# A change to a kernel

A Trainium2 kernel in Tile for eight cores. Each change is traced through the code before it is run; then its result is given, and at the end why.

## The inputs

From the reference program:

~~~python
D_MODEL = 1024
BATCH = 1
SEQ = 512
DEPTH = 1
HGRN_HEADS = 4
HGRN_HEAD_DIM = 128
HGRN_WIDTH = HGRN_HEADS * HGRN_HEAD_DIM
HGRN_CHUNK = 64
FOX_HEADS = 8
FOX_HEAD_DIM = 64
FOX_WIDTH = FOX_HEADS * FOX_HEAD_DIM
FOX_QBLOCK = 128
PEER_HEADS = 8
PEER_DK = 256
PEER_DK_HALF = PEER_DK // 2
N_KEYS = 128
N_EXPERTS = N_KEYS * N_KEYS
PEER_TOPK = 16
PEER_CHUNK = 128
RMS_EPS = 1e-6
_IN_SIZES = (HGRN_WIDTH, HGRN_WIDTH, HGRN_WIDTH, HGRN_WIDTH,
             FOX_WIDTH, FOX_WIDTH, FOX_WIDTH, FOX_HEADS,
             D_MODEL, D_MODEL)
IN_WIDTH = sum(_IN_SIZES)
IN_SPLITS = tuple(int(v) for v in np.cumsum(_IN_SIZES)[:-1])
kernel_name = "hgrn2_fox_gated_peer_block"
_drawn_inputs = setup_float32
def setup_float32(seed: int = 0) -> dict:
    key = jax.random.key(0)
    ks = jax.random.split(key, 16)
    f32 = jnp.float32
    nrm = lambda k, shape, s: jax.random.normal(k, shape, f32) * s
    return {
        "x": nrm(ks[0], (BATCH, SEQ, D_MODEL), 1.0),
        "norm_mix_w": 1.0 + nrm(ks[1], (DEPTH, D_MODEL), 0.02),
        "w_in": nrm(ks[2], (DEPTH, D_MODEL, IN_WIDTH), D_MODEL ** -0.5),
        "hgrn_lb_logits": nrm(ks[3], (DEPTH + 1, HGRN_WIDTH), 0.5),
        "hgrn_norm_w": 1.0 + nrm(ks[4], (DEPTH, HGRN_WIDTH), 0.02),
        "fox_f_bias": 2.0 + nrm(ks[5], (DEPTH, FOX_HEADS), 0.5),
        "w_branch_hgrn": nrm(ks[6], (DEPTH, HGRN_WIDTH, D_MODEL), HGRN_WIDTH ** -0.5),
        "w_branch_fox": nrm(ks[7], (DEPTH, FOX_WIDTH, D_MODEL), FOX_WIDTH ** -0.5),
        "w_out": nrm(ks[8], (DEPTH, D_MODEL, D_MODEL), D_MODEL ** -0.5),
        "norm_ffn_w": 1.0 + nrm(ks[9], (DEPTH, D_MODEL), 0.02),
        "peer_w_q": nrm(ks[10], (DEPTH, D_MODEL, PEER_HEADS * PEER_DK), D_MODEL ** -0.5),
        "peer_sub_keys": nrm(ks[11], (DEPTH, PEER_HEADS, 2, N_KEYS, PEER_DK_HALF), PEER_DK_HALF ** -0.5),
        "peer_u": nrm(ks[12], (DEPTH, N_EXPERTS, D_MODEL), D_MODEL ** -0.5),
        "peer_v": nrm(ks[13], (DEPTH, N_EXPERTS, D_MODEL), 0.5),
        "norm_final_w": 1.0 + nrm(ks[14], (D_MODEL,), 0.02),
    }
def setup_float32(seed=0):
    import zlib
    import numpy as np
    out = dict(_drawn_inputs(seed))
    spreads = {}
    factors = {'hgrn_norm_w': 3.012, 'norm_final_w': 2.874}
    for name, (base, spread) in spreads.items():
        noise = np.random.default_rng([zlib.crc32(name.encode()), seed]).standard_normal(out[name].shape)
        drawn = base * np.exp(spread * noise) if base else spread * noise
        out[name] = __import__('jax').numpy.asarray(drawn.astype(out[name].dtype))
    for name, factor in factors.items():
        out[name] = (out[name] * factor).astype(out[name].dtype)
    return out
def setup_inputs():
    return {k: jnp.asarray(v).astype(jnp.bfloat16) for k, v in setup_float32(0).items()}
~~~

## The kernel

This version passes the check below.

~~~python
import concourse.bass as bass
from concourse import mybir
from concourse.kernels.custom_comms.mesh import (
    tile_mesh_allgather_device,
    tile_mesh_alltoall_device,
    tile_mesh_einops_device,
    tile_mesh_reducescatter_device,
)
BF = mybir.dt.bfloat16
F32 = mybir.dt.float32
U32 = mybir.dt.uint32
A = mybir.AluOpType
AF = mybir.ActivationFunctionType
AX = mybir.AxisListType
RG = [list(range(8))]
ALL = ("core_a", "core_b", "hbm")
NQ = 4
def input_shard_spec():
    return {
        "hgrn_lb_logits": (None, ("core_a", "core_b")),
        "hgrn_norm_w": (None, ALL),
        "fox_f_bias": (None, ALL),
        "peer_w_q": (None, None, ALL),
        "peer_sub_keys": (None, ALL, None, None, None),
        "peer_u": (None, ALL, None),
        "peer_v": (None, ALL, None),
    }
def kernel(tc, ins, outs):
    nc = tc.nc
    V, S, G, PE, SP = nc.vector, nc.scalar, nc.gpsimd, nc.tensor, nc.sync
    pid = SP.partition_id()
    x = ins["x"]
    def after_dep(inst, before):
        tc.add_manual_dep(inst.ins, before.ins.name, mybir.DependencyInfo(mybir.DependencyClass.Sync, mybir.DependencyReason.DATA))
    w_in = ins["w_in"]
    with (
        tc.sbuf_pool(name="keep", bufs=1) as keep,
        tc.psum_pool(name="ps", bufs=1) as ps,
    ):
        def bank(dt=F32, tag="mx"):
            n = 512 if dt == F32 else 1024
            return ps.tile([128, n], dt, tag=tag, name=tag, bufs={"mx": 4, "ut": 2, "v": 2}[tag])
        ident = keep.tile([128, 128], BF, name="ident")
        G.memset(ident[:], 1.0)
        G.affine_select(ident[:], ident[:], pattern=[[-1, 128]], compare_op=A.is_equal, fill=0.0, base=0, channel_multiplier=1)
        epst = keep.tile([128, 1], F32, name="epst")
        V.memset(epst[:], 1e-6)
        mhalf = keep.tile([128, 4], F32, name="mhalf")
        V.memset(mhalf[:], -0.5)
        warm = keep.tile([128, 1], F32, name="warm")
        S.activation(warm[:], epst[:], AF.Silu)
        man = tc.manual_schedule(engines={V.engine})
        man.__enter__()
        peer_cm = tc.sbuf_pool(name="mixp", bufs=1)
        mp = peer_cm.__enter__()
        xt = [mp.tile([128, 1024], BF, name=f"x{i}", tag=f"x{i}") for i in range(4)]
        wn8 = mp.tile([8, 128], BF, name="wn8")
        for i in range(4):
            (SP if i % 2 == 0 else S).dma_start(out=xt[i][:], in_=x[0, 128 * i:128 * i + 128, :])
            if i == 1:
                S.dma_start(out=wn8[:], in_=ins["norm_mix_w"][0].rearrange("(k p) -> k p", k=8))
        wst = mp.tile([128, 8, 712], BF, name="wst")
        wv = mp.tile([128, 8, 192], BF, name="wv")
        def wcols(off, n):
            return w_in[0, :, bass.ds(off, n)].rearrange("(k p) c -> p k c", p=128)
        head = (pid // 2) * 128
        par = (pid % 2) * 64
        SP.dma_start(out=wst[:, :, 0:64], in_=wcols(pid * 64 + 2048, 64))
        SP.dma_start(out=wst[:, :, 64:128], in_=wcols(pid * 64 + 1536, 64))
        SP.dma_start(out=wst[:, :, 128:256], in_=wcols(head, 128))
        SP.dma_start(out=wst[:, :, 256:384], in_=wcols(head + 512, 128))
        SP.dma_start(out=wst[:, :, 384:448], in_=wcols(pid * 64 + 2560, 64))
        SP.dma_start(out=wst[:, :, 448:449], in_=wcols(pid + 3584, 1))
        SP.dma_start(out=wv[:, :, 0:64], in_=wcols(head + 1088 - par, 64))
        SP.dma_start(out=wv[:, :, 64:128], in_=wcols(pid * 64 + 1024, 64))
        SP.dma_start(out=wv[:, :, 128:192], in_=wcols(pid * 64 + 3072, 64))
        SP.dma_start(out=wst[:, :, 456:584], in_=wcols(pid * 128 + 3592, 128))
        SP.dma_start(out=wst[:, :, 584:712], in_=wcols(pid * 128 + 4616, 128))
        lbt = mp.tile([128, 2], BF, name="lbt")
        S.dma_start(out=lbt[:], in_=ins["hgrn_lb_logits"].rearrange("a c -> c a"))
        nwt = mp.tile([128, 1], BF, name="nwt")
        S.dma_start(out=nwt[64:128, :], in_=ins["hgrn_norm_w"].rearrange("a c -> c a"))
        fbt = mp.tile([128, 1], BF, name="fbt")
        S.dma_start(out=fbt[64:65, :], in_=ins["fox_f_bias"][:, :])
        wq = keep.tile([128, 8, 256], BF, name="wq")
        SP.dma_start(out=wq[:], in_=ins["peer_w_q"][0].rearrange("(k p) n -> p k n", p=128))
        keys = keep.tile([128, 2, 128], BF, name="keys")
        SP.dma_start(out=keys[:], in_=ins["peer_sub_keys"][0, 0].rearrange("a n d -> n a d"))
        ut = keep.tile([128, 8, 2048], BF, name="ut")
        us = []
        def load_u(es):
            for e in es:
                u = keep.tile([128, 1024], BF, tag="us", name="us", bufs=8)
                SP.dma_start(out=u[:], in_=ins["peer_u"][0, 128 * e:128 * e + 128, :])
                us.append(u)
        load_u(range(8))
        wab = mp.tile([128, 8, 1024], BF, name="wab")
        SP.dma_start(out=wab[0:64], in_=ins["w_branch_fox"][0].rearrange("(s p) n -> p s n", p=64))
        SP.dma_start(out=wab[64:128], in_=ins["w_branch_hgrn"][0].rearrange("(s p) n -> p s n", p=64))
        wout = mp.tile([128, 8, 1024], BF, name="wout")
        SP.dma_start(out=wout[:], in_=ins["w_out"][0].rearrange("(k p) n -> p k n", p=128))
        xown = mp.tile([64, 1024], BF, name="xown")
        for q in range(NQ):
            SP.dma_start(out=xown[q::4, :], in_=x[0, bass.ds(pid * 64 + 16 * q, 16), :])
        wfb = mp.tile([64, 1024], BF, name="wfb")
        SP.dma_start(out=wfb[:], in_=ins["norm_ffn_w"][0:1, :].partition_broadcast(64))
        load_u(range(8, 16))
        xT = mp.tile([128, 8, 512], BF, name="xT")
        ssq = mp.tile([128, 4], F32, name="ssq")
        rst = mp.tile([128, 4], F32, name="rst")
        junk = mp.tile([128, 1024], BF, name="junk")
        identf = mp.tile([128, 128], F32, name="identf")
        ones = mp.tile([128, 512], BF, name="ones")
        V.memset(ones[:], 1.0)
        fmask = mp.tile([128, 128], BF, name="fmask")
        V.memset(fmask[:], 0.0)
        hmask = mp.tile([128, 32], F32, name="hmask")
        V.memset(hmask[:], 1.0)
        vblk = mp.tile([128, 4, 4, 128], BF, name="vblk")
        V.memset(vblk[:], 0.0)
        V.tensor_copy(identf[:], ident[:])
        onef = mp.tile([128, 128], F32, name="onef")
        V.memset(onef[:], 1.0)
        pwn = bank(BF, "ut")
        PE.transpose(pwn[:, 0:8], wn8[:], ident[0:8, 0:8])
        wcol = mp.tile([128, 8], BF, name="wcol")
        V.tensor_copy(wcol[:], pwn[:, 0:8])
        pts = []
        for i in range(4):
            S.activation(junk[:], xt[i][:], AF.Square, accum_out=ssq[:, i:i + 1])
            pt = bank(BF)
            for k in range(8):
                PE.transpose(pt[:, 128 * k:128 * k + 128], xt[i][:, 128 * k:128 * k + 128], ident[:])
            V.tensor_tensor(xT[:, :, 128 * i:128 * i + 128], pt[:].rearrange("p (k t) -> p k t", k=8), wcol[:].unsqueeze(2).to_broadcast([128, 8, 128]), op=A.mult)
        prb = bank(F32, "ut")
        dg = mp.tile([128, 4, 128], F32, name="dg", tag="thf")
        V.tensor_scalar(rst[:], ssq[:], 1.0 / 1024, 1e-6, op0=A.mult, op1=A.add)
        G.tensor_tensor(rst[:], rst[:], mhalf[:], op=A.pow)
        for i in range(4):
            V.tensor_scalar(dg[:, i, :], identf[:], rst[:, i:i + 1], None, op0=A.mult)
            PE.matmul(prb[:, 128 * i:128 * i + 128], lhsT=onef[:], rhs=dg[:, i, :], start=True, stop=True)
        rbc = mp.tile([128, 512], F32, name="rbc")
        S.copy(rbc[:], prb[:])
        for j in range(4):
            G.affine_select(hmask[32 * j:32 * j + 32, :], hmask[32 * j:32 * j + 32, :], pattern=[[1, 32]], compare_op=A.is_ge, fill=0.0, base=0, channel_multiplier=-1)
        G.affine_select(fmask[:], fmask[:], pattern=[[-1, 128]], compare_op=A.is_ge, fill=-1e30, base=0, channel_multiplier=1)
        stb = mp.tile([128, 4, 128], BF, name="stb")
        G.memset(stb[:], 0.0)
        def proj(lo, n):
            p = bank()
            for k in range(8):
                PE.matmul(p[0:n, :], lhsT=wst[:, k, lo:lo + n], rhs=xT[:, k, :], start=(k == 0), stop=(k == 7))
            return p
        lb = mp.tile([128, 4], F32, name="lb")
        V.tensor_tensor(lb[:, 0:1], lbt[:, 0:1], lbt[:, 1:2], op=A.subtract)
        S.activation(lb[:, 1:2], lb[:, 0:1], AF.Tanh, scale=0.5)
        V.tensor_scalar(lb[:, 2:3], lb[:, 1:2], 0.25, 0.75, op0=A.mult, op1=A.add)
        V.tensor_scalar(lb[:, 3:4], lb[:, 1:2], -0.25, 0.25, op0=A.mult, op1=A.add)
        lbA, lbB = lb[:, 2:3], lb[:, 3:4]
        nlbB = mp.tile([128, 1], F32, name="nlbB")
        V.tensor_scalar(nlbB[:], lbB, -1.0, None, op0=A.mult)
        man.__exit__(None, None, None)
        def rs(out, p, lo=0, hi=128, **kw):
            return V.tensor_tensor(out, p[lo:hi, :], rbc[lo:hi, :], op=A.mult)
        pqg = proj(0, 128)
        fq = mp.tile([64, 512], BF, name="fq")
        V.scalar_tensor_tensor(fq[:], pqg[0:64, :], 0.125, rbc[0:64, :], op0=A.mult, op1=A.mult)
        sgz = mp.tile([128, 512], F32, name="sgz", tag="sc", bufs=2)
        rs(sgz[64:128, :], pqg, 64, 128)
        sg = mp.tile([128, 512], BF, name="sg")
        S.activation(sg[64:128, :].rearrange("p (s t q) -> p s q t", s=8, q=4), sgz[64:128, :].rearrange("p (s q t) -> p s q t", s=8, q=4), AF.Silu)
        pq = proj(128, 128)
        sqz = mp.tile([128, 512], F32, name="sqz", tag="sc", bufs=2)
        rs(sqz[:], pq)
        sq = mp.tile([128, 512], BF, name="sq")
        S.activation(sq[:], sqz[:], AF.Silu)
        pf = proj(256, 128)
        thf = mp.tile([128, 512], F32, name="thf", tag="thf")
        rs(thf[:], pf)
        last_silu = S.activation(thf[:], thf[:], AF.Tanh, scale=0.5)
        kk = mp.tile([128, 512], BF, name="kk")
        V.tensor_scalar(kk[:], thf[:], nlbB[:], lbB, op0=A.mult, op1=A.add)
        pk = proj(384, 65)
        fk = mp.tile([64, 512], BF, name="fk")
        rs(fk[:], pk, 0, 64)
        zf = mp.tile([128, 4, 512], F32, name="zf")
        rs(zf[64:65, 0, :], pk, 64, 65)
        V.tensor_scalar(zf[64:65, 0, :], zf[64:65, 0, :], fbt[64:65, :], None, op0=A.add)
        vh = mp.tile([128, 4, 128], BF, name="vh")
        vf = mp.tile([128, 4, 64], BF, name="vf")
        for i2 in range(2):
            pv = bank()
            for i in (2 * i2, 2 * i2 + 1):
                o = 192 * (i % 2)
                for k in range(8):
                    PE.matmul(pv[:, o:o + 192], lhsT=xT[:, k, 128 * i:128 * i + 128], rhs=wv[:, k, :], start=(k == 0), stop=(k == 7))
            for i in (2 * i2, 2 * i2 + 1):
                o = 192 * (i % 2)
                S.mul(vh[:, i, :], pv[:, o:o + 128], rst[:, i:i + 1])
                V.tensor_scalar(vf[:, i, :], pv[:, o + 128:o + 192], rst[:, i:i + 1], None, op0=A.mult)
        for j in range(4):
            G.tensor_copy(vblk[32 * j:32 * j + 32, :, j, :], vh[32 * j:32 * j + 32, :, :])
        gab = mp.tile([128, 8, 2, 64], BF, name="gab")
        for g in range(2):
            pg = proj(456 + 128 * g, 128)
            V.tensor_tensor(gab[:, :, g, :].rearrange("p s (t q) -> p s q t", q=4), pg[:].rearrange("p (s q t) -> p s q t", s=8, q=4), rbc[:].rearrange("p (s q t) -> p s q t", s=8, q=4), op=A.mult)
        gr = mp.tile([128, 8, 2, 64], BF, name="gr")
        tile_mesh_alltoall_device(tc, gr[:].rearrange("p s g t -> p s (g t)"), gab[:].rearrange("p s g t -> p s (g t)"), replica_groups=RG)
        lf = mp.tile([128, 512], F32, name="lf", tag="x0")
        i0 = S.activation(lf[:], thf[:], AF.Ln, bias=lbA, scale=lbB)
        L = mp.tile([128, 16, 32], F32, name="L", tag="x1")
        V.tensor_tensor_scan(L[:].rearrange("p c t -> p (c t)"), ones[:], lf[:], 0.0, op0=A.mult, op1=A.add)
        Lr = mp.tile([128, 16, 32], F32, name="Lr", tag="x2")
        V.tensor_tensor(Lr[:], L[:], L[:, :, 15:16].to_broadcast([128, 16, 32]), op=A.subtract)
        Lr2 = Lr[:].rearrange("p c t -> p (c t)")
        eq = mp.tile([128, 512], BF, name="eq")
        S.activation(eq[:], Lr2, AF.Exp)
        ek = mp.tile([128, 512], BF, name="ek")
        S.activation(ek[:], Lr2, AF.Exp, scale=-1.0)
        qd = mp.tile([128, 512], BF, name="qd")
        V.tensor_tensor(qd[:], sq[:], eq[:], op=A.mult)
        kd = mp.tile([128, 512], BF, name="kd")
        V.tensor_tensor(kd[:], kk[:], ek[:], op=A.mult)
        Fc = mp.tile([128, 15], F32, name="Fc")
        V.tensor_tensor(Fc[:].unsqueeze(2), L[:, 1:16, 15:16], L[:, 0:15, 15:16], op=A.subtract)
        S.activation(Fc[:], Fc[:], AF.Exp)
        ptk = bank(BF)
        for i in range(4):
            PE.transpose(ptk[:, 128 * i:128 * i + 128], kd[:, 128 * i:128 * i + 128], ident[:])
        kdn = mp.tile([128, 512], BF, name="kdn")
        V.tensor_copy(kdn[:], ptk[:, 0:512])
        psc = bank()
        for i in range(4):
            PE.matmul(psc[:, 128 * i:128 * i + 128], lhsT=kd[:, 128 * i:128 * i + 128], rhs=qd[:, 128 * i:128 * i + 128], start=True, stop=True)
        psc3 = psc[:].rearrange("p (i t) -> p i t", i=4)
        for j in range(4):
            r = slice(32 * j, 32 * j + 32)
            V.tensor_tensor(stb[r, :, 32 * j:32 * j + 32], psc3[r, :, 32 * j:32 * j + 32], hmask[r, :].unsqueeze(1).to_broadcast([32, 4, 32]), op=A.mult)
        Q = [None] * 16
        R = [None] * 16
        for i in range(4):
            pkv = bank()
            PE.matmul(pkv[:], lhsT=kdn[:, 128 * i:128 * i + 128], rhs=vblk[:, i].rearrange("p j v -> p (j v)"), start=True, stop=True)
            for j in range(4):
                c = 4 * i + j
                if c == 15:
                    break
                Q[c] = mp.tile([128, 128], F32, tag="Q", name="Q", bufs=3)
                if c == 0:
                    V.tensor_copy(Q[c][:], pkv[:, 0:128])
                else:
                    V.scalar_tensor_tensor(Q[c][:], Q[c - 1][:], Fc[:, c - 1:c], pkv[:, 128 * j:128 * j + 128], op0=A.mult, op1=A.add)
                R[c + 1] = mp.tile([128, 128], BF, tag="R", name="R", bufs=15)
                S.mul(R[c + 1][:], Q[c][:], Fc[:, c:c + 1])
        po = bank()
        for i in range(4):
            PE.matmul(po[:, 128 * i:128 * i + 128], lhsT=vh[:, i, :], rhs=stb[:, i, :], start=True, stop=False)
            for j in range(4):
                c = 4 * i + j
                if c:
                    PE.matmul(po[:, 32 * c:32 * c + 32], lhsT=R[c][:], rhs=qd[:, 32 * c:32 * c + 32], start=False, stop=(j == 3))
        osq = mp.tile([128, 512], BF, name="osq")
        S.activation(osq[:], po[:], AF.Square)
        pss = bank()
        PE.matmul(pss[:], lhsT=ones[:, 0:128], rhs=osq[:], start=True, stop=True)
        orr = mp.tile([128, 512], F32, name="orr")
        S.activation(orr[64:128], pss[64:128, :], AF.Ln, bias=epst[64:128, :], scale=1.0 / 128)
        S.activation(orr[64:128], orr[64:128], AF.Exp, scale=-0.5)
        ab = mp.tile([128, 8, 64], BF, name="ab")
        ab4 = ab[:].rearrange("p s (t q) -> p s q t", q=4)
        def perm(ap):
            return ap.rearrange("p (s q t) -> p s q t", s=8, q=4)
        ot = mp.tile([128, 512], F32, name="ot")
        V.tensor_tensor(ot[64:128].rearrange("p (s t q) -> p s q t", s=8, q=4), perm(po[64:128, :]), perm(orr[64:128]), op=A.mult)
        V.scalar_tensor_tensor(ab[64:128].rearrange("p s t -> p (s t)"), ot[64:128], nwt[64:128, :], sg[64:128, :], op0=A.mult, op1=A.mult)
        z = zf[64:65]
        V.tensor_scalar(z[:, 1, :], z[:, 0, :], -1.0, None, op0=A.mult)
        V.tensor_tensor(z[:, 1, :], z[:, 0, :], z[:, 1, :], op=A.max)
        i1 = S.activation(z[:, 1, :], z[:, 1, :], AF.Exp, scale=-1.0)
        after_dep(i1, last_silu)
        S.activation(z[:, 1, :], z[:, 1, :], AF.Ln, bias=1.0)
        V.scalar_tensor_tensor(z[:, 2, :], z[:, 0, :], 0.0, z[:, 1, :], op0=A.min, op1=A.subtract)
        V.tensor_tensor_scan(z[:, 3, :], ones[64:65, :], z[:, 2, :], 0.0, op0=A.mult, op1=A.add)
        pcb = bank(F32, "v")
        PE.matmul(pcb[:], lhsT=onef[64:65, :], rhs=z[:, 3, :], start=True, stop=True)
        cb = mp.tile([128, 512], F32, name="cb", tag="x3")
        S.copy(cb[:], pcb[:])
        mxs = mp.tile([128, 12], F32, name="mxs")
        PT = mp.tile([128, 4, 4, 128], BF, name="PT")
        for i in range(4):
            n = 128 * (i + 1)
            pS = bank(F32, "v")
            PE.matmul(pS[:, 0:n], lhsT=fq[:, 128 * i:n], rhs=fk[:, 0:n], start=True, stop=False)
            PE.matmul(pS[:, n - 128:n], lhsT=ident[:], rhs=fmask[:], start=False, stop=True)
            sc = mp.tile([128, 512], F32, tag="sc", name="sc", bufs=2)
            V.tensor_tensor(sc[:, 0:n], pS[:, 0:n], cb[:, 0:n], op=A.subtract)
            V.tensor_reduce(mxs[:, i:i + 1], sc[:, 0:n], axis=AX.X, op=A.max, negate=True)
            P = mp.tile([128, 512], BF, tag="P", name="P", bufs=2)
            S.activation(P[:, 0:n], sc[:, 0:n], AF.Exp, bias=mxs[:, i:i + 1], accum_out=mxs[:, 4 + i:5 + i])
            V.reciprocal(mxs[:, 8 + i:9 + i], mxs[:, 4 + i:5 + i])
            V.tensor_scalar(P[:, 0:n], P[:, 0:n], mxs[:, 8 + i:9 + i], None, op0=A.mult)
            ptp = bank(BF, "v")
            for j in range(i + 1):
                PE.transpose(ptp[:, 128 * j:128 * j + 128], P[:, 128 * j:128 * j + 128], ident[:])
            V.tensor_copy(PT[:, 0:i + 1, i, :], ptp[:, 0:n].rearrange("p (j t) -> p j t", t=128))
        pob = bank(F32, "v")
        for j in range(4):
            PE.matmul(pob[0:64, 128 * j:512], lhsT=vf[:, j, :], rhs=PT[:, j, j:4, :].rearrange("p i t -> p (i t)"), start=(j == 0), stop=(j == 3))
        S.copy(ab4[0:64], perm(pob[0:64, :]))
        rab = mp.tile([128, 8, 64], BF, name="rab")
        tile_mesh_alltoall_device(tc, rab[:], ab[:], replica_groups=RG)
        pa, pb = bank(), bank()
        for k in range(8):
            for s in range(8):
                PE.matmul(pa[:, 64 * k:64 * k + 64], lhsT=wab[64:128, s, 128 * k:128 * k + 128], rhs=rab[64:128, s, :], start=(s == 0), stop=(s == 7))
            for s in range(8):
                PE.matmul(pb[:, 64 * k:64 * k + 64], lhsT=wab[0:64, s, 128 * k:128 * k + 128], rhs=rab[0:64, s, :], start=(s == 0), stop=(s == 7))
        S.activation(gr[:], gr[:], AF.Tanh, scale=0.5)
        m1 = mp.tile([128, 8, 64], BF, name="m1")
        m2 = mp.tile([128, 8, 64], BF, name="m2")
        for hh in range(2):
            ks = slice(4 * hh, 4 * hh + 4)
            cs = slice(256 * hh, 256 * hh + 256)
            V.scalar_tensor_tensor(m1[:, ks, :], gr[:, ks, 0, :], 1.0, pa[:, cs].rearrange("p (k t) -> p k t", k=4), op0=A.add, op1=A.mult)
            V.scalar_tensor_tensor(m2[:, ks, :], gr[:, ks, 1, :], 1.0, pb[:, cs].rearrange("p (k t) -> p k t", k=4), op0=A.add, op1=A.mult)
            V.tensor_tensor(m1[:, ks, :], m1[:, ks, :], m2[:, ks, :], op=A.add)
        h2 = keep.tile([64, 1024], F32, name="h2")
        ph = [bank(), bank()]
        for hh in range(2):
            for k in range(8):
                PE.matmul(ph[hh][0:64, :], lhsT=m1[:, k, :], rhs=wout[:, k, 512 * hh:512 * hh + 512], start=(k == 0), stop=(k == 7))
            V.scalar_tensor_tensor(h2[:, 512 * hh:512 * hh + 512], ph[hh][0:64, :], 0.5, xown[:, 512 * hh:512 * hh + 512], op0=A.mult, op1=A.add)
        st2 = keep.tile([64, 4], F32, name="st2")
        S.activation(junk[0:64, :], h2[:], AF.Square, accum_out=st2[:, 0:1])
        V.tensor_scalar(st2[:, 1:2], st2[:, 0:1], 1.0 / 1024, 1e-6, op0=A.mult, op1=A.add)
        G.tensor_tensor(st2[:, 1:2], st2[:, 1:2], mhalf[0:64, 0:1], op=A.pow)
        h2d = nc.dram_tensor("h2d", [NQ, 16, 1024], F32)
        h2c = [keep.tile([128, 128], F32, name=f"h2c{q}") for q in range(NQ)]
        xn2 = mp.tile([64, 1024], BF, name="xn2")
        V.scalar_tensor_tensor(xn2[:], h2[:], st2[:, 1:2], wfb[:], op0=A.mult, op1=A.mult)
        pt2 = bank(BF)
        for k in range(8):
            PE.transpose(pt2[:, 64 * k:64 * k + 64], xn2[:, 128 * k:128 * k + 128], ident[0:64, 0:64])
        x2s = mp.tile([128, 512], BF, name="x2s")
        V.tensor_copy(x2s[:], pt2[:, 0:512])
        x2 = keep.tile([128, 8, 512], BF, name="x2")
        tile_mesh_allgather_device(tc, x2[:].rearrange("p k (r t) -> p k r t", r=8), x2s[:].rearrange("p (k t) -> p k t", k=8), "R p k t -> S p k R t", replica_groups=RG)
        ptq = [bank(BF, "ut"), bank(BF, "ut")]
        wqT = keep.tile([128, 2, 1024], BF, name="wqT")
        for p in range(2):
            for k in range(8):
                PE.transpose(ptq[p][:, 128 * k:128 * k + 128], wq[:, k, 128 * p:128 * p + 128], ident[:])
            S.copy(wqT[:, p, :], ptq[p][:])
        pkT = bank(BF, "ut")
        keyT = keep.tile([128, 2, 128], BF, name="keyT")
        for p in range(2):
            PE.transpose(pkT[:, 128 * p:128 * p + 128], keys[:, p, :], ident[:])
        V.tensor_copy(keyT[:].rearrange("p a n -> p (a n)"), pkT[:, 0:256])
        wsc = keep.tile([128, 8, 256], BF, name="wsc")
        for k2 in range(4):
            pw = bank(F32, "ut")
            for kk2 in range(2):
                k = 2 * k2 + kk2
                for p in range(2):
                    PE.matmul(pw[:, 256 * kk2 + 128 * p:256 * kk2 + 128 * p + 128], lhsT=wqT[:, p, 128 * k:128 * k + 128], rhs=keyT[:, p, :], start=True, stop=True)
            S.copy(wsc[:, 2 * k2:2 * k2 + 2, :].rearrange("p k n -> p (k n)"), pw[:])
        for e in range(16):
            pu = bank(BF, "ut")
            for k in range(8):
                PE.transpose(pu[:, 128 * k:128 * k + 128], us[e][:, 128 * k:128 * k + 128], ident[:])
            pu3 = pu[:].rearrange("p (k n) -> p k n", k=8)
            V.tensor_copy(ut[:, 0:4, 128 * e:128 * e + 128], pu3[:, 0:4, :])
            S.copy(ut[:, 4:8, 128 * e:128 * e + 128], pu3[:, 4:8, :])
        peer_cm.__exit__(None, None, None)
        with tc.sbuf_pool(name="peer", bufs=1, reuse_waits="tile") as pp:
            iot = pp.tile([128, 128, 16], BF, name="iot")
            G.iota(iot[:], pattern=[[1, 128], [0, 16]], base=0, channel_multiplier=0, allow_small_or_imprecise_dtypes=True)
            iob = pp.tile([128, 16], F32, name="iob")
            G.iota(iob[:], pattern=[[1, 16]], base=0, channel_multiplier=0, allow_small_or_imprecise_dtypes=True)
            s0a = pp.tile([128, NQ, 256], F32, name="s0a")
            for q2 in range(2):
                pss2 = bank()
                for q in (2 * q2, 2 * q2 + 1):
                    for k in range(8):
                        mm = PE.matmul(pss2[:, 256 * (q % 2):256 * (q % 2) + 256], lhsT=x2[:, k, q::4], rhs=wsc[:, k, :], start=(k == 0), stop=(k == 7))
                        first_mm = mm if q + k == 0 else first_mm
                    S.copy(s0a[:, q, :], pss2[:, 256 * (q % 2):256 * (q % 2) + 256])
            vt = pp.tile([128, 16, 1024], BF, name="vt")
            for q in range(NQ):
                d = SP.dma_start(out=h2d[q], in_=h2[q::4, :])
                after_dep(d, first_mm)
            for q in range(NQ):
                S.dma_start(out=h2c[q][:], in_=h2d[q].rearrange("t (b n) -> (t b) n", b=8))
            cidx = [None] * NQ
            def topk(q):
                s0 = s0a[:, q].rearrange("p (a n) -> p a n", a=2)
                s1 = pp.tile([128, 2, 128], F32, tag="s1", name="s1", bufs=1)
                vv = pp.tile([128, 2, 16], F32, tag="vv", name="vv", bufs=2)
                ix = pp.tile([128, 2, 16], U32, tag="ix", name="ix", bufs=2)
                two = range(2)
                for p in two:
                    V.max(vv[:, p, 0:8], s0[:, p, :])
                for p in two:
                    V.match_replace(s1[:, p, :], vv[:, p, 0:8], s0[:, p, :], -3e38)
                for p in two:
                    V.max(vv[:, p, 8:16], s1[:, p, :])
                for p in two:
                    V.max_index(ix[:, p, 0:8], vv[:, p, 0:8], s0[:, p, :])
                ca = pp.tile([128, 16, 16], F32, tag="ca", name="ca", bufs=1)
                V.tensor_tensor(ca[:], vv[:, 0, :].unsqueeze(2).to_broadcast([128, 16, 16]), vv[:, 1:2, :].to_broadcast([128, 16, 16]), op=A.add)
                for p in two:
                    V.max_index(ix[:, p, 8:16], vv[:, p, 8:16], s1[:, p, :])
                ixf = pp.tile([128, 2, 16], BF, tag="ixf", name="ixf", bufs=2)
                ca2 = ca[:].rearrange("p a b -> p (a b)")
                cb2 = pp.tile([128, 256], F32, tag="cb2", name="cb2", bufs=1)
                tv = pp.tile([128, 16], F32, tag="tv", name="tv", bufs=2)
                ti = pp.tile([128, 16], U32, tag="ti", name="ti", bufs=2)
                gt = pp.tile([128, 3, 16], F32, tag="gt", name="gt", bufs=2)
                gs = pp.tile([128, 2], F32, tag="gs", name="gs", bufs=2)
                V.max(tv[:, 0:8], ca2)
                V.tensor_copy(ixf[:], ix[:])
                V.match_replace(cb2[:], tv[:, 0:8], ca2, -3e38)
                V.max_index(ti[:, 0:8], tv[:, 0:8], ca2)
                V.max(tv[:, 8:16], cb2[:])
                jk = pp.tile([128, 2, 16], U32, tag="jk", name="jk", bufs=2)
                V.max_index(ti[:, 8:16], tv[:, 8:16], cb2[:])
                V.tensor_scalar(gt[:, 0, :], tv[:], tv[:, 0:1], None, op0=A.subtract)
                S.activation(gt[:, 0, :], gt[:, 0, :], AF.Tanh, scale=0.5)
                V.tensor_scalar(jk[:, 0, :], ti[:], 4, None, op0=A.logical_shift_right)
                V.tensor_scalar(jk[:, 1, :], ti[:], 15, None, op0=A.bitwise_and)
                eqt = pp.tile([128, 2, 16, 16], BF, tag="eqt", name="eqt", bufs=1)
                co = pp.tile([128, 3, 16], BF, tag="co", name="co", bufs=2)
                V.tensor_tensor(eqt[:], jk[:].unsqueeze(3).to_broadcast([128, 2, 16, 16]), iob[:].unsqueeze(1).unsqueeze(1).to_broadcast([128, 2, 16, 16]), op=A.is_equal)
                V.tensor_scalar(gt[:, 1, :], gt[:, 0, :], -1.0, 1.0, op0=A.mult, op1=A.add)
                V.tensor_tensor(eqt[:], eqt[:], ixf[:].unsqueeze(2).to_broadcast([128, 2, 16, 16]), op=A.mult)
                V.reciprocal(gt[:, 1, :], gt[:, 1, :])
                with nc.allow_low_precision(reason="exact small integers, one nonzero term each"):
                    V.tensor_reduce(co[:, 0:2, :], eqt[:], axis=AX.X, op=A.add)
                V.scalar_tensor_tensor(gt[:, 2, :], gt[:, 0, :], 1.0, gt[:, 1, :], op0=A.add, op1=A.mult)
                V.tensor_reduce(gs[:, 0:1], gt[:, 2, :], axis=AX.X, op=A.add)
                V.reciprocal(gs[:, 1:2], gs[:, 0:1])
                V.tensor_scalar(co[:, 2, :], gt[:, 2, :], gs[:, 1:2], None, op0=A.mult)
                rc = pp.tile([16, 8, 48], BF, tag="rc", name="rc", bufs=2)
                tile_mesh_einops_device(tc, rc[:], co[:].rearrange("p a b -> p (a b)"), rearrange="R (S i) c -> S i R c", replica_groups=RG, stream="idx")
                cidx[q] = rc
            grt = [None] * NQ
            hot = [None] * NQ
            def gates_a(q):
                rc = cidx[q]
                rt = pp.tile([16, 3, 128], BF, tag="rt", name="rt", bufs=2)
                V.tensor_copy(rt[:].rearrange("p v (r k) -> p r v k", r=8), rc[:].rearrange("p r (v k) -> p r v k", v=3))
                pti = bank(BF, "ut")
                for v in range(3):
                    PE.transpose(pti[:, 16 * v:16 * v + 16], rt[:, v, :], ident[0:16, 0:16])
                it = pp.tile([128, 3, 16], BF, tag="it", name="it", bufs=2)
                V.tensor_copy(it[:].rearrange("p v i -> p (v i)"), pti[:, 0:48])
                oq = pp.tile([128, 128, 16], BF, tag="oq", name="oq", bufs=2)
                op_ = pp.tile([128, 128, 16], BF, tag="op", name="op", bufs=2)
                V.tensor_tensor(oq[:], iot[:], it[:, 1:2, :].to_broadcast([128, 128, 16]), op=A.is_equal)
                V.tensor_tensor(op_[:], iot[:], it[:, 0:1, :].to_broadcast([128, 128, 16]), op=A.is_equal)
                V.tensor_tensor(op_[:], op_[:], it[:, 2:3, :].to_broadcast([128, 128, 16]), op=A.mult)
                hot[q] = (oq, op_)
            def gates_b(q):
                oq, op_ = hot[q]
                gsd = pp.tile([128, 8, 16, 16], BF, tag="gsd", name="gsd", bufs=2)
                for t4 in range(4):
                    pg = bank(F32, "ut")
                    for t in range(4):
                        i = 4 * t4 + t
                        PE.matmul(pg[:, 128 * t:128 * t + 128], lhsT=oq[:, :, i], rhs=op_[:, :, i], start=True, stop=True)
                    S.copy(gsd[:, :, :, 4 * t4:4 * t4 + 4].rearrange("p s a t -> p (s a) t"), pg[:].rearrange("p (t e) -> p e t", t=4))
                gq = pp.tile([128, 8, 256], BF, tag="gq", name="gq", bufs=NQ)
                tile_mesh_alltoall_device(tc, gq[:], gsd[:].rearrange("p s a t -> p s (a t)"), replica_groups=RG, stream="g")
                grt[q] = gq
            at = pp.tile([128, 16, 4, 128], BF, name="at", tag="at")
            last_mm = [None]
            def upart(es):
                for e in es:
                    pu = bank()
                    for k in range(8):
                        mm = PE.matmul(pu[:], lhsT=ut[:, k, 128 * e:128 * e + 128], rhs=x2[:, k, :], start=(k == 0), stop=(k == 7))
                    if e < 8:
                        d = SP.dma_start(out=vt[:, 2 * e:2 * e + 2, :], in_=ins["peer_v"][0, 256 * e:256 * e + 256, :].rearrange("(a p) d -> p a d", p=128))
                        after_dep(d, first_mm if e == 0 else last_mm[0])
                    last_mm[0] = mm
                    S.activation(at[:, e].rearrange("p q m -> p m q"), pu[:].rearrange("p (m q) -> p m q", q=4), AF.Gelu)
            wts = [None] * NQ
            def weigh(q, hh):
                if hh == 0:
                    wts[q] = pp.tile([128, 16, 8, 16], BF, tag="wt", name="wt", bufs=2)
                es = slice(8 * hh, 8 * hh + 8)
                V.tensor_tensor(wts[q][:, es], at[:, es, q, :].rearrange("p a (r t) -> p a r t", r=8), grt[q][:].rearrange("p r (a t) -> p a r t", a=16)[:, es], op=A.mult)
            def vhalf(q, ys, hh):
                wt = wts[q]
                py = bank(F32, "v")
                for e in range(16):
                    PE.matmul(py[:], lhsT=wt[:, e].rearrange("p r t -> p (r t)"), rhs=vt[:, e, 512 * hh:512 * hh + 512], start=(e == 0), stop=(e == 15))
                (S.copy if hh == 0 else V.tensor_copy)(ys[:, 512 * hh:512 * hh + 512], py[:])
            def vsend(q, ys):
                yr = pp.tile([128, 128], BF, tag="yr", name="yr", bufs=2)
                tile_mesh_reducescatter_device(tc, yr[:], ys[:], "R (S t) (b n) -> S (t b) n", {"b": 8}, replica_groups=RG)
                return yr
            def finish(q, yr):
                V.tensor_tensor(h2c[q][:], h2c[q][:], yr[:], op=A.add)
                jk2 = pp.tile([128, 128], BF, tag="jk2", name="jk2", bufs=2)
                st3 = pp.tile([128, 3], F32, tag="st3", name="st3", bufs=2)
                S.activation(jk2[:], h2c[q][:], AF.Square, accum_out=st3[:, 0:1])
                prs = bank()
                PE.matmul(prs[:, 0:1], lhsT=blk[:].rearrange("p g j -> p (g j)"), rhs=st3[:, 0:1], start=True, stop=True)
                V.tensor_scalar(st3[:, 1:2], prs[:, 0:1], 1.0 / 1024, 1e-6, op0=A.mult, op1=A.add)
                G.tensor_tensor(st3[:, 2:3], st3[:, 1:2], mhalf[:, 0:1], op=A.pow)
                yo = pp.tile([128, 128], BF, tag="yo", name="yo", bufs=2)
                V.scalar_tensor_tensor(yo[:], h2c[q][:], st3[:, 2:3], wlb[:], op0=A.mult, op1=A.mult)
                ya = pp.tile([128, 8, 128], BF, tag="ya", name="ya", bufs=2)
                tile_mesh_allgather_device(tc, ya[:], yo[:], "R p f -> S p R f", replica_groups=RG, stream="ag")
                SP.dma_start(out=outs[0][0].rearrange("(r q t) (b n) -> q (t b) r n", r=8, q=4, b=8)[q], in_=ya[:])
            blk = pp.tile([128, 16, 8], F32, name="blk")
            G.memset(blk[:], 1.0)
            G.affine_select(blk[:], blk[:], pattern=[[-8, 16], [0, 8]], compare_op=A.is_ge, fill=0.0, base=0, channel_multiplier=1)
            G.affine_select(blk[:], blk[:], pattern=[[8, 16], [0, 8]], compare_op=A.is_ge, fill=0.0, base=7, channel_multiplier=-1)
            man = tc.manual_schedule(engines={V.engine})
            man.__enter__()
            yst = [pp.tile([128, 1024], BF, tag="ys", name="ys", bufs=2) for _ in range(2)] * 2
            topk(0)
            upart(range(0, 4))
            topk(1)
            upart(range(4, 6))
            gates_a(0)
            upart(range(6, 8))
            gates_b(0)
            topk(2)
            upart(range(8, 11))
            gates_a(1)
            upart(range(11, 13))
            gates_b(1)
            topk(3)
            wlb = pp.tile([128, 128], BF, name="wlb")
            for t in range(16):
                d = SP.dma_start(out=wlb[8 * t:8 * t + 8, :], in_=ins["norm_final_w"].rearrange("(b n) -> b n", b=8))
                after_dep(d, last_mm[0])
            weigh(0, 0)
            upart(range(13, 16))
            gates_a(2)
            weigh(0, 1)
            vhalf(0, yst[0], 0)
            gates_b(2)
            gates_a(3)
            weigh(1, 0)
            weigh(1, 1)
            vhalf(0, yst[0], 1)
            y0 = vsend(0, yst[0])
            gates_b(3)
            vhalf(1, yst[1], 0)
            weigh(2, 0)
            weigh(2, 1)
            vhalf(1, yst[1], 1)
            y1 = vsend(1, yst[1])
            vhalf(2, yst[2], 0)
            weigh(3, 0)
            weigh(3, 1)
            vhalf(2, yst[2], 1)
            finish(0, y0)
            y2 = vsend(2, yst[2])
            vhalf(3, yst[3], 0)
            finish(1, y1)
            vhalf(3, yst[3], 1)
            finish(2, y2)
            y3 = vsend(3, yst[3])
            finish(3, y3)
            man.__exit__(None, None, None)
~~~

## The check

Each version is built for the chip and then run in the instruction-level simulator with its race detector on. The run must end, and the outputs must be finite and agree with the reference within bounds. A version can fail by a data race, a semaphore race, a deadlock, NaN or inf, wrong values, a read of memory that it has not written, or a refusal by the build. The simulator fills memory that was never written with NaN and refuses most reads of bytes that still belong to an earlier tile. Tile gives a tile its slot at its first write; tiles of one tag take their slots in the order in which the code first writes them, while other ready work may be reordered; a deadlock over slots is found when the kernel is built.

## Change 1, to the kernel above

~~~diff
--- before.py
+++ after.py
@@ -30,6 +30,9 @@
     V, S, G, PE, SP = nc.vector, nc.scalar, nc.gpsimd, nc.tensor, nc.sync
     pid = SP.partition_id()
     x = ins["x"]
+    def later(inst, before):
+        tc.add_manual_dep(inst.ins, before.ins.name, mybir.DependencyInfo(mybir.DependencyClass.NoSync, mybir.DependencyReason.DATA))
+        return inst
     def after_dep(inst, before):
         tc.add_manual_dep(inst.ins, before.ins.name, mybir.DependencyInfo(mybir.DependencyClass.Sync, mybir.DependencyReason.DATA))
     w_in = ins["w_in"]
@@ -47,9 +50,8 @@
         V.memset(epst[:], 1e-6)
         mhalf = keep.tile([128, 4], F32, name="mhalf")
         V.memset(mhalf[:], -0.5)
-        warm = keep.tile([128, 1], F32, name="warm")
-        S.activation(warm[:], epst[:], AF.Silu)
-        man = tc.manual_schedule(engines={V.engine})
+        S.preload_act_table_set("silu_and_others")
+        man = tc.manual_schedule(engines={V.engine, PE.engine})
         man.__enter__()
         peer_cm = tc.sbuf_pool(name="mixp", bufs=1)
         mp = peer_cm.__enter__()
@@ -99,19 +101,25 @@
         SP.dma_start(out=wab[64:128], in_=ins["w_branch_hgrn"][0].rearrange("(s p) n -> p s n", p=64))
         wout = mp.tile([128, 8, 1024], BF, name="wout")
         SP.dma_start(out=wout[:], in_=ins["w_out"][0].rearrange("(k p) n -> p k n", p=128))
-        xown = mp.tile([64, 1024], BF, name="xown")
-        for q in range(NQ):
-            SP.dma_start(out=xown[q::4, :], in_=x[0, bass.ds(pid * 64 + 16 * q, 16), :])
-        wfb = mp.tile([64, 1024], BF, name="wfb")
-        SP.dma_start(out=wfb[:], in_=ins["norm_ffn_w"][0:1, :].partition_broadcast(64))
+        xown = mp.tile([128, 512], BF, name="xown")
+        wfb = mp.tile([128, 512], BF, name="wfb")
+        for hh in range(2):
+            for q in range(NQ):
+                SP.dma_start(out=xown[64 * hh + q:64 * hh + 64:4, :], in_=x[0, bass.ds(pid * 64 + 16 * q, 16), 512 * hh:512 * hh + 512])
+            SP.dma_start(out=wfb[64 * hh:64 * hh + 64, :], in_=ins["norm_ffn_w"][0:1, 512 * hh:512 * hh + 512].partition_broadcast(64))
         load_u(range(8, 16))
+        ones = mp.tile([128, 512], BF, name="ones")
+        V.memset(ones[:], 1.0)
+        pwarm = bank(F32, "v")
+        def keep_warm(n):
+            for _ in range(n):
+                PE.matmul(pwarm[:], lhsT=ones[:, 0:128], rhs=ones[:], start=True, stop=True)
+        keep_warm(8)
         xT = mp.tile([128, 8, 512], BF, name="xT")
         ssq = mp.tile([128, 4], F32, name="ssq")
         rst = mp.tile([128, 4], F32, name="rst")
         junk = mp.tile([128, 1024], BF, name="junk")
         identf = mp.tile([128, 128], F32, name="identf")
-        ones = mp.tile([128, 512], BF, name="ones")
-        V.memset(ones[:], 1.0)
         fmask = mp.tile([128, 128], BF, name="fmask")
         V.memset(fmask[:], 0.0)
         hmask = mp.tile([128, 32], F32, name="hmask")
@@ -131,16 +139,13 @@
             pt = bank(BF)
             for k in range(8):
                 PE.transpose(pt[:, 128 * k:128 * k + 128], xt[i][:, 128 * k:128 * k + 128], ident[:])
+            keep_warm(1)
             V.tensor_tensor(xT[:, :, 128 * i:128 * i + 128], pt[:].rearrange("p (k t) -> p k t", k=8), wcol[:].unsqueeze(2).to_broadcast([128, 8, 128]), op=A.mult)
-        prb = bank(F32, "ut")
-        dg = mp.tile([128, 4, 128], F32, name="dg", tag="thf")
-        V.tensor_scalar(rst[:], ssq[:], 1.0 / 1024, 1e-6, op0=A.mult, op1=A.add)
-        G.tensor_tensor(rst[:], rst[:], mhalf[:], op=A.pow)
-        for i in range(4):
-            V.tensor_scalar(dg[:, i, :], identf[:], rst[:, i:i + 1], None, op0=A.mult)
-            PE.matmul(prb[:, 128 * i:128 * i + 128], lhsT=onef[:], rhs=dg[:, i, :], start=True, stop=True)
-        rbc = mp.tile([128, 512], F32, name="rbc")
-        S.copy(rbc[:], prb[:])
+        pair = mp.tile([128, 128], F32, name="pair")
+        G.tensor_copy(pair[:, 0:64], identf[:, 0:64])
+        G.tensor_copy(pair[:, 64:128], identf[:, 64:128])
+        G.tensor_copy(pair[64:128, 0:64], identf[64:128, 64:128])
+        G.tensor_copy(pair[0:64, 64:128], identf[0:64, 0:64])
         for j in range(4):
             G.affine_select(hmask[32 * j:32 * j + 32, :], hmask[32 * j:32 * j + 32, :], pattern=[[1, 32]], compare_op=A.is_ge, fill=0.0, base=0, channel_multiplier=-1)
         G.affine_select(fmask[:], fmask[:], pattern=[[-1, 128]], compare_op=A.is_ge, fill=-1e30, base=0, channel_multiplier=1)
@@ -151,6 +156,16 @@
             for k in range(8):
                 PE.matmul(p[0:n, :], lhsT=wst[:, k, lo:lo + n], rhs=xT[:, k, :], start=(k == 0), stop=(k == 7))
             return p
+        pqg = proj(0, 128)
+        prb = bank(F32, "ut")
+        dg = mp.tile([128, 4, 128], F32, name="dg", tag="thf")
+        V.tensor_scalar(rst[:], ssq[:], 1.0 / 1024, 1e-6, op0=A.mult, op1=A.add)
+        G.tensor_tensor(rst[:], rst[:], mhalf[:], op=A.pow)
+        for i in range(4):
+            V.tensor_scalar(dg[:, i, :], identf[:], rst[:, i:i + 1], None, op0=A.mult)
+            PE.matmul(prb[:, 128 * i:128 * i + 128], lhsT=onef[:], rhs=dg[:, i, :], start=True, stop=True)
+        rbc = mp.tile([128, 512], F32, name="rbc")
+        S.copy(rbc[:], prb[:])
         lb = mp.tile([128, 4], F32, name="lb")
         V.tensor_tensor(lb[:, 0:1], lbt[:, 0:1], lbt[:, 1:2], op=A.subtract)
         S.activation(lb[:, 1:2], lb[:, 0:1], AF.Tanh, scale=0.5)
@@ -162,7 +177,6 @@
         man.__exit__(None, None, None)
         def rs(out, p, lo=0, hi=128, **kw):
             return V.tensor_tensor(out, p[lo:hi, :], rbc[lo:hi, :], op=A.mult)
-        pqg = proj(0, 128)
         fq = mp.tile([64, 512], BF, name="fq")
         V.scalar_tensor_tensor(fq[:], pqg[0:64, :], 0.125, rbc[0:64, :], op0=A.mult, op1=A.mult)
         sgz = mp.tile([128, 512], F32, name="sgz", tag="sc", bufs=2)
@@ -186,6 +200,7 @@
         zf = mp.tile([128, 4, 512], F32, name="zf")
         rs(zf[64:65, 0, :], pk, 64, 65)
         V.tensor_scalar(zf[64:65, 0, :], zf[64:65, 0, :], fbt[64:65, :], None, op0=A.add)
+        exp_set = later(S.preload_act_table_set("natural_log_exp_and_others"), last_silu)
         vh = mp.tile([128, 4, 128], BF, name="vh")
         vf = mp.tile([128, 4, 64], BF, name="vf")
         for i2 in range(2):
@@ -208,6 +223,7 @@
         tile_mesh_alltoall_device(tc, gr[:].rearrange("p s g t -> p s (g t)"), gab[:].rearrange("p s g t -> p s (g t)"), replica_groups=RG)
         lf = mp.tile([128, 512], F32, name="lf", tag="x0")
         i0 = S.activation(lf[:], thf[:], AF.Ln, bias=lbA, scale=lbB)
+        later(i0, exp_set)
         L = mp.tile([128, 16, 32], F32, name="L", tag="x1")
         V.tensor_tensor_scan(L[:].rearrange("p c t -> p (c t)"), ones[:], lf[:], 0.0, op0=A.mult, op1=A.add)
         Lr = mp.tile([128, 16, 32], F32, name="Lr", tag="x2")
@@ -265,7 +281,7 @@
         PE.matmul(pss[:], lhsT=ones[:, 0:128], rhs=osq[:], start=True, stop=True)
         orr = mp.tile([128, 512], F32, name="orr")
         S.activation(orr[64:128], pss[64:128, :], AF.Ln, bias=epst[64:128, :], scale=1.0 / 128)
-        S.activation(orr[64:128], orr[64:128], AF.Exp, scale=-0.5)
+        last_norm = S.activation(orr[64:128], orr[64:128], AF.Exp, scale=-0.5)
         ab = mp.tile([128, 8, 64], BF, name="ab")
         ab4 = ab[:].rearrange("p s (t q) -> p s q t", q=4)
         def perm(ap):
@@ -277,7 +293,7 @@
         V.tensor_scalar(z[:, 1, :], z[:, 0, :], -1.0, None, op0=A.mult)
         V.tensor_tensor(z[:, 1, :], z[:, 0, :], z[:, 1, :], op=A.max)
         i1 = S.activation(z[:, 1, :], z[:, 1, :], AF.Exp, scale=-1.0)
-        after_dep(i1, last_silu)
+        later(i1, exp_set)
         S.activation(z[:, 1, :], z[:, 1, :], AF.Ln, bias=1.0)
         V.scalar_tensor_tensor(z[:, 2, :], z[:, 0, :], 0.0, z[:, 1, :], op0=A.min, op1=A.subtract)
         V.tensor_tensor_scan(z[:, 3, :], ones[64:65, :], z[:, 2, :], 0.0, op0=A.mult, op1=A.add)
@@ -296,7 +312,7 @@
             V.tensor_tensor(sc[:, 0:n], pS[:, 0:n], cb[:, 0:n], op=A.subtract)
             V.tensor_reduce(mxs[:, i:i + 1], sc[:, 0:n], axis=AX.X, op=A.max, negate=True)
             P = mp.tile([128, 512], BF, tag="P", name="P", bufs=2)
-            S.activation(P[:, 0:n], sc[:, 0:n], AF.Exp, bias=mxs[:, i:i + 1], accum_out=mxs[:, 4 + i:5 + i])
+            last_exp = S.activation(P[:, 0:n], sc[:, 0:n], AF.Exp, bias=mxs[:, i:i + 1], accum_out=mxs[:, 4 + i:5 + i])
             V.reciprocal(mxs[:, 8 + i:9 + i], mxs[:, 4 + i:5 + i])
             V.tensor_scalar(P[:, 0:n], P[:, 0:n], mxs[:, 8 + i:9 + i], None, op0=A.mult)
             ptp = bank(BF, "v")
@@ -315,7 +331,8 @@
                 PE.matmul(pa[:, 64 * k:64 * k + 64], lhsT=wab[64:128, s, 128 * k:128 * k + 128], rhs=rab[64:128, s, :], start=(s == 0), stop=(s == 7))
             for s in range(8):
                 PE.matmul(pb[:, 64 * k:64 * k + 64], lhsT=wab[0:64, s, 128 * k:128 * k + 128], rhs=rab[0:64, s, :], start=(s == 0), stop=(s == 7))
-        S.activation(gr[:], gr[:], AF.Tanh, scale=0.5)
+        gelu_set = later(later(S.preload_act_table_set("gelu_and_others"), last_exp), last_norm)
+        later(S.activation(gr[:], gr[:], AF.Tanh, scale=0.5), gelu_set)
         m1 = mp.tile([128, 8, 64], BF, name="m1")
         m2 = mp.tile([128, 8, 64], BF, name="m2")
         for hh in range(2):
@@ -324,27 +341,29 @@
             V.scalar_tensor_tensor(m1[:, ks, :], gr[:, ks, 0, :], 1.0, pa[:, cs].rearrange("p (k t) -> p k t", k=4), op0=A.add, op1=A.mult)
             V.scalar_tensor_tensor(m2[:, ks, :], gr[:, ks, 1, :], 1.0, pb[:, cs].rearrange("p (k t) -> p k t", k=4), op0=A.add, op1=A.mult)
             V.tensor_tensor(m1[:, ks, :], m1[:, ks, :], m2[:, ks, :], op=A.add)
-        h2 = keep.tile([64, 1024], F32, name="h2")
-        ph = [bank(), bank()]
-        for hh in range(2):
-            for k in range(8):
-                PE.matmul(ph[hh][0:64, :], lhsT=m1[:, k, :], rhs=wout[:, k, 512 * hh:512 * hh + 512], start=(k == 0), stop=(k == 7))
-            V.scalar_tensor_tensor(h2[:, 512 * hh:512 * hh + 512], ph[hh][0:64, :], 0.5, xown[:, 512 * hh:512 * hh + 512], op0=A.mult, op1=A.add)
-        st2 = keep.tile([64, 4], F32, name="st2")
-        S.activation(junk[0:64, :], h2[:], AF.Square, accum_out=st2[:, 0:1])
-        V.tensor_scalar(st2[:, 1:2], st2[:, 0:1], 1.0 / 1024, 1e-6, op0=A.mult, op1=A.add)
-        G.tensor_tensor(st2[:, 1:2], st2[:, 1:2], mhalf[0:64, 0:1], op=A.pow)
+        h2 = keep.tile([128, 512], F32, name="h2")
+        ph = bank()
+        for k in range(8):
+            for hh in range(2):
+                wo = PE.matmul(ph[64 * hh:64 * hh + 64, :], lhsT=m1[:, k, :], rhs=wout[:, k, 512 * hh:512 * hh + 512], start=(k == 0), stop=(k == 7))
+        V.scalar_tensor_tensor(h2[:], ph[:], 0.5, xown[:], op0=A.mult, op1=A.add)
+        st2 = keep.tile([128, 4], F32, name="st2")
+        S.activation(junk[:, 0:512], h2[:], AF.Square, accum_out=st2[:, 0:1])
+        pst = bank()
+        PE.matmul(pst[:, 0:1], lhsT=pair[:], rhs=st2[:, 0:1], start=True, stop=True)
+        V.tensor_scalar(st2[:, 1:2], pst[:, 0:1], 1.0 / 1024, 1e-6, op0=A.mult, op1=A.add)
+        G.tensor_tensor(st2[:, 1:2], st2[:, 1:2], mhalf[:, 0:1], op=A.pow)
         h2d = nc.dram_tensor("h2d", [NQ, 16, 1024], F32)
         h2c = [keep.tile([128, 128], F32, name=f"h2c{q}") for q in range(NQ)]
-        xn2 = mp.tile([64, 1024], BF, name="xn2")
+        xn2 = mp.tile([128, 512], BF, name="xn2")
         V.scalar_tensor_tensor(xn2[:], h2[:], st2[:, 1:2], wfb[:], op0=A.mult, op1=A.mult)
         pt2 = bank(BF)
-        for k in range(8):
-            PE.transpose(pt2[:, 64 * k:64 * k + 64], xn2[:, 128 * k:128 * k + 128], ident[0:64, 0:64])
-        x2s = mp.tile([128, 512], BF, name="x2s")
-        V.tensor_copy(x2s[:], pt2[:, 0:512])
+        for k in range(4):
+            xtr = PE.transpose(pt2[:, 128 * k:128 * k + 128], xn2[:, 128 * k:128 * k + 128], ident[:])
+        x2s = mp.tile([128, 8, 64], BF, name="x2s")
+        V.tensor_copy(x2s[:].rearrange("p (h k) t -> p k h t", h=2), pt2[:, 0:512].rearrange("p (k h t) -> p k h t", k=4, h=2))
         x2 = keep.tile([128, 8, 512], BF, name="x2")
-        tile_mesh_allgather_device(tc, x2[:].rearrange("p k (r t) -> p k r t", r=8), x2s[:].rearrange("p (k t) -> p k t", k=8), "R p k t -> S p k R t", replica_groups=RG)
+        tile_mesh_allgather_device(tc, x2[:].rearrange("p k (r t) -> p k r t", r=8), x2s[:], "R p k t -> S p k R t", replica_groups=RG)
         ptq = [bank(BF, "ut"), bank(BF, "ut")]
         wqT = keep.tile([128, 2, 1024], BF, name="wqT")
         for p in range(2):
@@ -367,7 +386,9 @@
         for e in range(16):
             pu = bank(BF, "ut")
             for k in range(8):
-                PE.transpose(pu[:, 128 * k:128 * k + 128], us[e][:, 128 * k:128 * k + 128], ident[:])
+                tr = PE.transpose(pu[:, 128 * k:128 * k + 128], us[e][:, 128 * k:128 * k + 128], ident[:])
+                if k == 0 and e >= 8:
+                    later(tr, wo if e < 12 else xtr)
             pu3 = pu[:].rearrange("p (k n) -> p k n", k=8)
             V.tensor_copy(ut[:, 0:4, 128 * e:128 * e + 128], pu3[:, 0:4, :])
             S.copy(ut[:, 4:8, 128 * e:128 * e + 128], pu3[:, 4:8, :])
@@ -387,8 +408,9 @@
                     S.copy(s0a[:, q, :], pss2[:, 256 * (q % 2):256 * (q % 2) + 256])
             vt = pp.tile([128, 16, 1024], BF, name="vt")
             for q in range(NQ):
-                d = SP.dma_start(out=h2d[q], in_=h2[q::4, :])
-                after_dep(d, first_mm)
+                for hh in range(2):
+                    d = SP.dma_start(out=h2d[q][:, 512 * hh:512 * hh + 512], in_=h2[64 * hh + q:64 * hh + 64:4, :])
+                    after_dep(d, first_mm)
             for q in range(NQ):
                 S.dma_start(out=h2c[q][:], in_=h2d[q].rearrange("t (b n) -> (t b) n", b=8))
             cidx = [None] * NQ
@@ -533,20 +555,20 @@
             gates_a(1)
             upart(range(11, 13))
             gates_b(1)
+            weigh(0, 0)
             topk(3)
+            weigh(0, 1)
             wlb = pp.tile([128, 128], BF, name="wlb")
             for t in range(16):
                 d = SP.dma_start(out=wlb[8 * t:8 * t + 8, :], in_=ins["norm_final_w"].rearrange("(b n) -> b n", b=8))
                 after_dep(d, last_mm[0])
-            weigh(0, 0)
             upart(range(13, 16))
             gates_a(2)
-            weigh(0, 1)
             vhalf(0, yst[0], 0)
+            weigh(1, 0)
+            weigh(1, 1)
             gates_b(2)
             gates_a(3)
-            weigh(1, 0)
-            weigh(1, 1)
             vhalf(0, yst[0], 1)
             y0 = vsend(0, yst[0])
             gates_b(3)
@@ -558,13 +580,13 @@
             vhalf(2, yst[2], 0)
             weigh(3, 0)
             weigh(3, 1)
+            finish(0, y0)
             vhalf(2, yst[2], 1)
-            finish(0, y0)
             y2 = vsend(2, yst[2])
             vhalf(3, yst[3], 0)
             finish(1, y1)
             vhalf(3, yst[3], 1)
+            y3 = vsend(3, yst[3])
             finish(2, y2)
-            y3 = vsend(3, yst[3])
             finish(3, y3)
             man.__exit__(None, None, None)
~~~

### Trace

1. The hunks, in order:
   - `later`: a NoSync edge helper.
   - The Silu warm-up becomes `S.preload_act_table_set`; the first manual region now also covers PE.
   - `xown`, `wfb` go from [64,1024] to [128,512]; `ones` moves up; `pwarm` (tag "v") and `keep_warm` are added.
   - `pair` is built on G; `proj(0, 128)` moves before the `rst`/`dg`/`prb`/`rbc` block.
   - Table preloads `exp_set` and `gelu_set` are added, with edges.
   - `h2`, `st2`, `xn2` are refolded to 128 partitions, `x2s` becomes [128,8,64]; `pst` is added; two "mx" banks become one `ph`.
   - Transposes for `e >= 8` get edges from `wo`/`xtr`.
   - The `h2d` stores are split by half.
   - The `weigh`, `finish` and `vsend` calls move.

2. Does the early manual PE order stall? PE runs 8 warm matmuls (needing only `ones`, memset earlier on V), the `pwn` transpose, four groups of 8 transposes plus one warm matmul, `proj(0, 128)`, then four `prb` matmuls. The four `pt` banks fill "mx"; `pqg` is the fifth and takes the slot of the first `pt`, released by its V multiply into `xT`, which stands earlier in V's order. `prb` is the second "ut" tile, and `rst`/`dg` follow the `xT` multiplies on V without needing `pqg`. No cycle forms.

3. Does `pwarm` hold a "v" slot for ever? Its last access is the fourth `keep_warm(1)`. The tag has two slots and `pcb` comes next, so it can be released. Each warm matmul has `start=True` and its result is never read; output is [128,512] fp32, one bank of 2 KiB. That closes.

4. Is `pair` correct and written before its read? `identf` is copied from `ident` on V before the G copies. Two copies fill all 128 columns, then `pair[64:128, 0:64]` takes `identf[64:128, 64:128]` and `pair[0:64, 64:128]` takes `identf[0:64, 0:64]`. Hence pair[p,m] is 1 exactly when p and m agree modulo 64. The `pst` matmul then adds the two half-row sums of squares of a token into both partitions, and 1/1024 stays the right divisor.

5. Do the interleaved groups in `ph` destroy each other? For k=0, hh=0 writes partitions 0..63 and hh=1 writes 64..127, both with `start=True`. The Trainium skill's PSUM page says the cleared region is the bank times the written quadrants, so quadrants 0-1 and 2-3 are independent. The groups close at k=7. Output starts 0 and 64 are legal column tiles.

6. Does the refold keep its indices? Partition 64h+t of `h2` holds columns 512h..512h+511 of token t. `xown[64 * hh + q:64 * hh + 64:4, :]` has 16 rows, matching 16 source rows; all 128 partitions are filled over 2 x 4 loads. Transpose k gives columns (h,t) for feature block 4h+k. The copy maps `(h k) t` from `(k h t)`: k=1, h=1 lands in block 5, as wanted. `x2s` is [128,8,64], accepted by the gather pattern. The stores `h2d[q][:, 512hh..]` read 16 rows of 512. All agree.

7. Can the table edges or transpose edges deadlock? `exp_set` follows `last_silu`, the tanh on `thf`; `i0` and `i1` follow `exp_set`. `gelu_set` follows `last_exp` and `last_norm`, neither of which needs the later tanh of `gr`. For e=8..11 the first transpose follows `wo`, for 12..15 `xtr`. Loads of `us` 8..15 need transposes 0..7, which carry no edge, and the `wo` chain uses no "ut" bank after `prb`. No cycle is visible. The removed Sync dependency from `last_silu` to `i1` ordered two instructions of S, whose queue the skill calls strict FIFO, and the new edges keep that order through `exp_set`.

8. Do the late moves of `finish` and `vsend` hold? `yr` has two slots: y0, y1, y2, y3. `finish(0, y0)` precedes `vsend(2, ...)`, and `finish(1, y1)` precedes `vsend(3, ...)`, so slots come free in code order. `finish(0, y0)` before `vhalf(2, yst[2], 1)` only delays V, and y0 was sent long before.

9. Does `weigh(1, *)` have its inputs? It now comes after `upart(range(13, 16))`, and `grt[1]` was set by `gates_b(1)`. `wt` has two slots, for q=0 and q=1. It holds.

10. Does `weigh(0, 0)` have its inputs? It reads `at[:, 0:8, 0, :]`, written by `upart` 0..7, and `grt[0]` from `gates_b(0)`. It holds.

11. Does `weigh(0, 1)` have its inputs? With hh=1, `es = slice(8, 16)`, and V reads `at[:, es, q, :]`, blocks 8 to 15 of q=0. The calls before it are `upart` for 0-3, 4-5, 6-7, 8-10 and 11-12. Blocks 8..12 are therefore written. The sequence now is `topk(3)`, `weigh(0, 1)`, the `wlb` loads, then `upart(range(13, 16))`. The only writer of `at[:, 13]`, `at[:, 14]`, `at[:, 15]` is `S.activation(at[:, e]..., AF.Gelu)` in that later call. Before the change `weigh(0, 1)` stood after it.

12. Might the scheduler put the Gelu writes first? Dependencies are recorded in code order: the read at `weigh(0, 1)` finds no earlier writer for blocks 13..15, and the Gelu writes become write-after-read followers of it. V is also in a manual schedule. `at` has one tile and no memset, so nothing else fills these bytes. Per partition, block 13 starts at 13 x 512 x 2 = 13312 bytes into `at`; those bytes are either unwritten or left by a tile of the closed `mixp` pool, since `peer` opens after `mixp` is closed.

13. Weighing: the read of blocks 13..15 occurs on every schedule, and the simulator refuses the old tile's bytes or meets its NaN fill. NaN propagating through `wt` into `py` would be only the later consequence. The other places close as traced; the preload call's own body is not printed. The expected first failure is a read of memory not yet written under `at`.

Verdict before the run: it reads memory that it has not written, or goes out of bounds (chance of passing: 3 in 100).

### Result

The version read memory that it had not written, or went out of bounds.

~~~text
concourse.bass_interp.WorkerFailure: Worker process crashed during simulation: 2 (exit code 1), 6 (exit code 1), 7 (exit code 1), 8 (exit code 1)
Worker 2 raised RuntimeError: Attempt to read data for sbuf tensor at_1132 (id: 145) accessed memory that's potentially conflicting with
- wout_168 (line 102, id: 31)
- xown_170 (line 104, id: 32)
(The other workers' errors are in this exception's `raised`, and on stderr.)
~~~

## Trying a fix

Step 11 found this fault. `at_1132` is `at`, read by `weigh(0, 1)` before `upart(range(13, 16))` fills blocks 13 to 15; `wout_168` (line 102) and `xown_170` (line 104) are the `mixp` tiles whose bytes it meets. The read must follow that `upart`; its old place does.

~~~diff
--- before.py
+++ after.py
@@ -558,5 +558,4 @@
             weigh(0, 0)
             topk(3)
-            weigh(0, 1)
             wlb = pp.tile([128, 128], BF, name="wlb")
             for t in range(16):
@@ -565,4 +564,5 @@
             upart(range(13, 16))
             gates_a(2)
+            weigh(0, 1)
             vhalf(0, yst[0], 0)
             weigh(1, 0)
~~~

All 16 blocks of `at` now have their Gelu writes in the code before `weigh(0, 1)` reads blocks 8 to 15, so the read waits for them. `weigh(0, 0)` stays early, since it reads blocks 0 to 7 only. `wt` still gets q=0 before q=1, and no tile is added. The risk left is a fault in the refolded tail or the moved `finish` calls that the first failure hid; the trace of both holds. Chance of passing: 91 in 100.

The patched version passed the check.

The run confirms that no check fails once `weigh(0, 1)` follows `upart(range(13, 16))`; the patched version was not run on a chip. It is a cure: every block of `at` has its write in the code before the read. It gives up the early place of `weigh(0, 1)`, while `weigh(0, 0)` stays ahead of `topk(3)`. By the code, directly before `gates_a(2)` would serve too. The passing run proves no other hunk alone.

## Why change 1 failed

Tile orders conflicting accesses by the order of the code: of the writes to the bytes it reads, a read of an SBUF tile waits only for those that stand before it, and a write that stands later becomes its follower. That rule decides the case: with no write of blocks 13 to 15 before the read, there is nothing for the read to wait for. Before the change, the place of `weigh(0, 1)` behind the last `upart` protected these lines. A chip would be harmed too (not run): by the code, three of the 16 expert blocks of quarter 0 would be weighted with stale bytes.

The trace in hindsight. The forecast before the first run was right. Steps 11 and 12 decided it, and both hold; the offset in step 12 recounts as 13 x 512 x 2 = 13312 bytes. Step 13 left open whether the read would be refused or meet the NaN fill: it was refused. The patched version ran to the end with the preload calls in it, though their body stays unseen.

To carry over. When a consumer call is moved ahead of a producer call in Tile code, list the exact slice it reads and check that the calls before it write every block of that slice.
